# A change to a kernel

A Trainium2 kernel in raw Bass. Each change is traced through the code before it is run; then its result is given, and at the end why.

## The inputs

From the reference program:

~~~python
D_MODEL = 1024
BATCH = 1
SEQ = 512
DEPTH = 1
EPS = 1e-6
HG_HEADS = 8
HG_DK = 128
HG_DV = D_MODEL // HG_HEADS
HG_KW = HG_HEADS * HG_DK
HG_VW = HG_HEADS * HG_DV
HG_CHUNK = 32
CONV_WIDTH = D_MODEL
CONV_K = 31
IN_SIZES = (HG_KW, HG_KW, HG_VW, HG_VW, CONV_WIDTH, CONV_WIDTH, D_MODEL, D_MODEL)
IN_SPLITS = tuple(int(s) for s in np.cumsum(IN_SIZES)[:-1])
N_IN = sum(IN_SIZES)
PEER_HEADS = 8
PEER_NKEYS = 128
PEER_EXPERTS = PEER_NKEYS * PEER_NKEYS
PEER_DQ = 256
PEER_TOPK = 16
PEER_BLOCK = 128
DEPTH_2 = 2
N_MIXERS = 3
HEAD_DIM = 64
BLOCK = 128
D_FF = 4 * D_MODEL
A_HEADS = D_MODEL // HEAD_DIM
A_GROUPS = ((128, 1, 6), (512, 4, 5), (2048, 16, 5))
B_HEADS = D_MODEL // (2 * HEAD_DIM)
C_HEADS = D_MODEL // HEAD_DIM
C_KV_HEADS = 4
C_GROUP = C_HEADS // C_KV_HEADS
GRID_W = 64
ROPE_THETA = 10000.0
AXIS_ROPE_DIM = HEAD_DIM // 2
NUM_BUCKETS = 32
REL_MAX_DISTANCE = 1024
REL_BIAS_HEADS = A_HEADS
_drawn_inputs = setup_inputs
def setup_inputs(seed=0):
    out = dict(first_inputs(seed))
    for name, value in second_inputs(seed + 1).items():
        if name != "x":
            out[name + "_2"] = value
    return out
def setup_inputs(seed=0):
    import zlib
    import numpy as np
    out = dict(_drawn_inputs(seed))
    spreads = {}
    factors = {'ada_b': 2.876,
     'norm1_g': 6.731,
     'hg_norm_g': 8.0,
     'conv_b': 7.927,
     'conv_ln_g': 8.0,
     'conv_ln_b': 8.0,
     'norm2_g': 6.133,
     'norm_mix_g_2': 4.848,
     'norm_final_g_2': 8.237,
     'b_lambda_2': 4.903,
     'b_subln_g_2': 46.441,
     'norm_mlp_g_2': 3.424}
    for name, (base, spread) in spreads.items():
        noise = np.random.default_rng([zlib.crc32(name.encode()), seed]).standard_normal(out[name].shape)
        drawn = base * np.exp(spread * noise) if base else spread * noise
        out[name] = jnp.asarray(drawn.astype(out[name].dtype))
    for name, factor in factors.items():
        out[name] = (out[name] * factor).astype(out[name].dtype)
    return out
~~~

## The kernel

This version passes the check below. Parts that the changes do not touch are left out, as marked.

~~~python
from contextlib import ExitStack, contextmanager
import numpy as np
import concourse.bass as bass
from concourse import mybir
from concourse.alu_op_type import AluOpType as ALU
P = 128
T = 512
D = 1024
KT = D // P
TT = T // P
EPS = 1e-6
HEADS = 8
CONV_K = 31
LEVELS = (64, 32, 16, 8, 4, 2, 1)
PEER_HEADS, NKEYS, TOPK = 8, 128, 16
SLOTS = PEER_HEADS * TOPK
A_HEADS = 16
# ... lines 18 to 25 left out
RING = 4
BANKS = 4
# ... lines 28 to 43 left out
class Steps:
    def __init__(self, eng, sem):
        self.eng, self.sem, self.count, self.regs = eng, sem, 0, []
# ... lines 47 to 51 left out
    def mark(self, ins):
        ins.then_inc(self.sem, 1)
        self.count += 1
    def wait(self):
        self.eng.wait_ge(self.sem, self.value())
    def done(self, ins):
        self.mark(ins)
        self.wait()
    @contextmanager
    def loop(self, n, per):
        at = self.count
        with self.eng.Fori(0, n) as i:
            self.regs.append((i, per))
            yield i
            self.regs.pop()
        assert self.count - at == per, (self.count - at, per)
        self.count = at + n * per
def build(nc, panels, xT, cols, consts, lmask, keysT, oh, rel, blam, outT, gdram, adram, btab, strips_dram):
    F32 = mybir.dt.float32
    U32 = mybir.dt.uint32
    ACT = mybir.ActivationFunctionType
    AX = mybir.AxisListType
    v_, s_, g_, t_ = nc.vector, nc.scalar, nc.gpsimd, nc.tensor
    ctx = ExitStack()
    with ctx:
        def sb(name, shape, dt=F32):
            return ctx.enter_context(nc.sbuf_tensor(name, shape, dt))
        F32R = mybir.dt.float32r
        def both(name, shape):
            with nc.sbuf_tensor(name, shape, F32) as t:
                pass
            return t, ctx.enter_context(nc.sbuf_tensor(name + "_r", shape, F32R))
        def sem(name):
            return ctx.enter_context(nc.semaphore(name))
        ps = ctx.enter_context(nc.psum_tensor("ps", [P, 8, 512], F32))
        hT = sb("hT", [P, KT, T])
        BF16 = mybir.dt.bfloat16
        uT, uT_r = both("uT", [P, KT, T])
# ... lines 90 to 96 stand in the diff
        ones = sb("ones", [P, P])
        act_out = sb("act_out", [P, 1, T])
        rbs = sb("rbs", [35, 16])
        ada = sb("ada", [P, 48])
        small = sb("small", [P, 96])
        with nc.sbuf_tensor("arena", [P, 27520], F32) as arena:
            pass
# ... lines 104 to 110 stand in the diff
            a = arena[:, at:at + n]
            if len(shape) == 1:
                return a
            names = "abcd"[:len(shape)]
            return a.rearrange("p (" + " ".join(names) + ") -> p " + " ".join(names),
                               **{names[k]: shape[k] for k in range(1, len(shape))})
        og, cv, sga, sgb = (view(4096 * n, KT, T) for n in range(4))
        og_r, cv_r, sga_r = parts[:3]
        at = 4096
        ohs = arena[0:35, 20000:22048].rearrange("p (a b) -> p a b", a=2)
        gtab = arena[0:16, 23000:25048].rearrange("p (a b) -> p a b", a=2)
        lm = arena[:, 18944:19968].bitcast(U32).rearrange("p (a b) -> p a b", a=8)
        osc = view(25100, T)
        ulo = part_x
        cvh = part_x
        lam = view(25700, 4, 64)
        lamt = view(25956, 64)
        qb = view(at, 2, T)
        kb = view(at + 1024, 2, T)
        vb = view(at + 2048, 2, TT, P)
        gb = view(at + 3072, 2, T)
        eb = view(at + 4096, T)
        fb = view(at + 4608, T)
        lf = view(at + 5120, T)
        bb = view(at + 5632, T)
        eq = view(at + 6144, T)
        ek = view(at + 6656, T)
        qoff = view(at + 7168, 4, P)
        koff = view(at + 7680, 4, P)
        db = view(at + 8192, 2, T)
        sd = view(at + 9216, 2, TT, P)
        soff = view(at + 10240, 2, 6, P)
        ob = view(at + 11776, T)
        osq = view(at + 12288, T)
        sg = view(16384, 2, T)
        glu = view(16384 + 1024, T + 32)
        mu = view(16384 + 2048, T)
        qpeer = view(0, 16, T)
# ... lines 149 to 156 stand in the diff
        cand = view(24576, 2048)
        oneh = cand
        tops = sb("tops", [P, PEER_HEADS, TOPK])
# ... lines 160 to 169 stand in the diff
        qT, kT = (view(4096 * n, KT, T) for n in range(2))
        qT_r = parts[0]
        vtok = view(8192, TT, D)
        pb = view(12288, 2, 2, TT, T)
        strip = view(20480, 2, STRIP)
        pt = view(22272, 2, TT, T)
        qs = sq[:, 3:5, :]
# ... lines 177 to 183 stand in the diff
        rz = sb("rz", [P, 2, TT])
        mx = sb("mx", [P, 2, TT])
        zt = sb("zt", [P, 2, TT])
        lbt = sb("lbt", [P, 24])
        lamc = sb("lamc", [P, 4])
        subc = sb("subc", [P, 1])
        alb = view(12288, 3, T)
        w_slot = [sem(f"w_slot{i}") for i in range(RING)]
        hi_ready, lo_ready = sem("hi_ready"), sem("lo_ready")
        gemm_done = sem("gemm_done")
        bank_free = [sem(f"bank_free{i}") for i in range(BANKS)]
        x_in, c_in, in_ready = sem("x_in"), sem("c_in"), sem("in_ready")
        dve_step, ones_set = sem("dve_step"), sem("ones_set")
        sq_ready, u_ready = sem("sq_ready"), sem("u_ready")
        stat_done, rs_ms, rs_sqrt = sem("stat_done"), sem("rs_ms"), sem("rs_sqrt")
        silu_c = sem("silu_c")
        strips_out = sem("strips_out")
        tab_done, tab_sb, tab_dram = sem("tab_done"), sem("tab_sb"), sem("tab_dram")
        lb_sem = sem("lb_sem")
        f_ready, lf_ready, b_ready, ek_ready = sem("f_ready"), sem("lf_ready"), sem("b_ready"), sem("ek_ready")
        off_ready, off_done, soff_ready = sem("off_ready"), sem("off_done"), sem("soff_ready")
        d_ready, e_ready, x_ready = sem("d_ready"), sem("e_ready"), sem("x_ready")
        lvl_done, lvl_evac, v_free = sem("lvl_done"), sem("lvl_evac"), sem("v_free")
        o_copied, osq_ready, og_ready = sem("o_copied"), sem("osq_ready"), sem("og_ready")
        cv_ready, mean_done, xc_ready, cvn_ready, cvs_ready = (sem(n) for n in (
            "cv_ready", "mean_done", "xc_ready", "cvn_ready", "cvs_ready"))
# ... lines 210 to 217 stand in the diff
        a_in = [sem(f"a_in{i}") for i in range(4)]
        vt_done, vt_sb = sem("vt_done"), sem("vt_sb")
        g_in = [sem(f"g_in{i}") for i in range(2)]
        hid_ready = [sem(f"hid_ready{i}") for i in range(3)]
        strip_in = [[sem(f"strip_in{s}{i}") for i in range(2)] for s in range(2)]
        att = []
        for s in range(2):
            att.append({n: sem(f"{n}_{s}") for n in (
                "staged", "lg_done", "nm_ready", "p_ready", "pn_ready", "tr_done", "pt_ready", "av_done",
                "o_ready", "oT_ready", "lse")})
        al_ready, alb_done, alb_sb = sem("al_ready"), sem("alb_done"), sem("alb_sb")
        bsq_ready = sem("bsq_ready")
        out_done, carried = sem("out_done"), sem("carried")
        block = ctx.enter_context(nc.Block())
        def col(name, k=0):
            return cc[:, COLS[name] + k:COLS[name] + k + 1]
        @block.sync
        def _(sp):
            for j in range(RING):
                sp.dma_start(ring[:, j], panels[j]).then_inc(w_slot[j], 16)
            with sp.Fori(0, 8 * Q_END // RING - 1) as i:
                for j in range(RING):
                    sp.wait_ge(gemm_done, i * RING + (j + 1))
                    sp.dma_start(ring[:, j], panels[i * RING + (RING + j)]).then_inc(w_slot[j], 16)
            sp.wait_ge(u_ready, 72)
            sp.dma_start(outT, sq[:]).then_inc(out_done, 16)
            sp.wait_ge(out_done, 16)
        @block.tensor
        def _(pe):
            not_split = [8 * Q_HEADS]
            def start_panel(q8, j, split, unit=8):
                if unit == 4:
                    pe.wait_ge(lo_ready, q8 * 4 + (j + 1 - not_split[0]))
                    pe.wait_ge(bank_free[j], q8 * 1 + 0)
                    return
                if split:
# ... lines 254 to 258 left out
            def panel(q8, j, x, n=T, unit=8, ready=None):
# ... lines 260 to 262 left out
                for k in range(KT):
                    if ready:
                        pe.wait_ge(ready[0], ready[1] + k + 1)
                    if split:
                        wh, wl = (w[:, j % RING, k, :] for w in (high_w, ring_r))
                        xh, xl = (part[:, k, :] for part in x)
                        t_.matmul(out, wh, xh, start=(k == 0), stop=False)
                        t_.matmul(out, wh, xl, start=False, stop=False)
                        last = t_.matmul(out, wl, xh, start=False, stop=(k == KT - 1))
                    else:
                        last = t_.matmul(out, ring[:, j % RING, k, :], x[:, k, 0:n], start=(k == 0), stop=(k == KT - 1))
                last.then_inc(gemm_done, 1)
            def panel_tok(q8, j, x):
                start_panel(q8, j, True)
                for tt in range(TT):
                    out = ps[:, j % BANKS, tt * P:(tt + 1) * P]
                    for k in range(KT):
                        wh, wl = (w[:, j % RING, k, :] for w in (high_w, ring_r))
                        xh, xl = (part[:, k, tt * P:(tt + 1) * P] for part in x)
                        t_.matmul(out, xh, wh, start=(k == 0), stop=False)
                        t_.matmul(out, xl, wh, start=False, stop=False)
                        last = t_.matmul(out, xh, wl, start=False, stop=(k == KT - 1))
                last.then_inc(gemm_done, 1)
            def stat(idx, tiles, ready, at):
                if idx:
                    pe.wait_ge(rs_ms, idx)
                for k, tile in enumerate(tiles):
                    pe.wait_ge(ready, at + k + 1)
                    last = t_.matmul(ps[:, 4, :], ones[:], tile, start=(k == 0), stop=(k == len(tiles) - 1))
                last.then_inc(stat_done, 1)
            def normed(r):
                return u_ready, KT * (r + (1 if r else 0))
            def square_sum(r, k):
# ... lines 296 to 298 left out
                ins = t_.matmul(ps[:, 4, :], ones[:], sq[:, k, :], start=(k == 0), stop=(k == KT - 1))
                if k == KT - 1:
                    ins.then_inc(stat_done, 1)
# ... lines 302 to 308 left out
            for tab in range(2):
                for half in range(2):
                    last = t_.matmul(ps[0:16, 4 + 2 * tab + half, :], rbs[:], ohs[:, tab, half * 512:half * 512 + 512],
                                     start=True, stop=True)
            last.then_inc(tab_done, 1)
# ... lines 314 to 317 left out
            cvec = small[:, 0:8].unsqueeze(2)
# ... lines 319 to 321 left out
            def head_off(h):
# ... lines 323 to 325 left out
                t_.matmul(ps[:, 5, 0:P], koff[:, 0, :], qoff[:, 0, :], start=True, stop=True)
                t_.matmul(ps[:, 5, P:2 * P], koff[:, 2, :], qoff[:, 3, :], start=True, stop=True).then_inc(off_done, 1)
                t_.matmul(ps[:, 6, 0:2 * P], koff[:, 3, :], qoff[:, 1:3, :], start=True, stop=True)
                t_.matmul(ps[:, 6, 2 * P:4 * P], koff[:, 1, :], qoff[:, 1:3, :], start=True, stop=True).then_inc(off_done, 1)
            def head_level(h, hh, n):
# ... lines 331 to 337 left out
                for tt in range(TT):
                    if n < 7:
                        a = b = sq[:, n, tt * P:(tt + 1) * P]
                    else:
                        a, b = kb[:, hh, tt * P:(tt + 1) * P], qb[:, hh, tt * P:(tt + 1) * P]
                    last = t_.matmul(ps[:, bank, tt * P:(tt + 1) * P], a, b, start=True, stop=True)
                last.then_inc(lvl_done, 1)
            PAIRS = {(0, 1): 0, (2, 3): 1, (0, 2): 2, (0, 3): 3, (1, 2): 4, (1, 3): 5}
            def head_pv(h, hh):
                pe.wait_ge(soff_ready, h * 2 + 2)
                pe.wait_ge(lvl_evac, h * 8 + 9)
                for j in range(TT):
                    for i in range(j + 1):
                        S = sd[:, hh, j, :] if i == j else soff[:, hh, PAIRS[i, j], :]
                        last = t_.matmul(ps[:, 6, j * P:(j + 1) * P], vb[:, hh, i, :], S, start=(i == 0), stop=(i == j))
                last.then_inc(v_free, 1)
            def head_stat(h):
                pe.wait_ge(rs_ms, h * 1 + RS_HEAD)
                pe.wait_ge(osq_ready, h * 1 + 1)
                t_.matmul(ps[:, 4, :], ones[:], osq[:], start=True, stop=True).then_inc(stat_done, 1)
# ... lines 358 to 383 left out
            with pe.Fori(0, HEADS // 2 - 1) as i:
# ... lines 385 to 407 left out
            with pe.Fori(0, KT - 1) as i:
                for j in range(4, 8):
                    gates_panel(i + Q_GATES, j)
                for j in range(4):
                    gates_panel(i + (Q_GATES + 1), j)
            for j in range(4, 8):
                gates_panel(Q_GATES + KT - 1, j)
            for k in range(KT):
                pe.wait_ge(cv_ready, k + 1)
                last = t_.matmul(ps[:, 5, :], ones[:], cv[:, k, :], start=(k == 0), stop=(k == KT - 1))
            last.then_inc(mean_done, 1)
            for j in range(KT):
                if j == 4:
                    stat(RS_LN, [sq[:, k, :] for k in range(KT)], lnsq_ready, 0)
                panel(Q_WA, j, (uT_r, og_r), ready=None if j else (in_ready, 0))
            for j in range(KT):
                panel(Q_WB, j, (cvh, cv_r), ready=None if j else (in_ready, KT))
            for j in range(KT):
                panel(Q_WOUT, j, (uT_r, sga_r), ready=None if j else (m_ready, 0))
                behind(1, j)
            norm(1)
            for j in range(16):
                panel(Q_WQ + j // 8, j % 8, (uT_r, sq_r), ready=None if j else normed(1))
            for b in range(BANKS):
                pe.wait_ge(bank_free[b], 2 * (Q_WQ + 2))
            pe.wait_ge(ky_in, 16)
            for hp in range(16):
                if hp >= 4:
                    pe.wait_ge(sc_sb, hp - 3)
                for tt in range(TT):
                    last = t_.matmul(ps[:, hp % 4, tt * P:(tt + 1) * P], qpeer[:, hp, tt * P:(tt + 1) * P], ky[:, hp, :],
                                     start=True, stop=True)
                last.then_inc(sc_done, 1)
            pe.wait_ge(sc_sb, 16)
            for tt in range(TT):
                with pe.Fori(0, 3) as i:
# ... lines 444 to 450 stand in the diff
                    for j in range(4):
                        for par in range(2):
                            n = c * 8 + (tt * 32 + 2 * j + par)
# ... lines 454 to 461 stand in the diff
                for j in range(4):
                    panel(i + (2 * Q_PEER + PER_TILE * TT), j, (uT_r, sq_r), unit=4)
            pe.wait_ge(g_evac, 130)
            def up(q, ready=None):
                for j in range(8):
                    panel(q, j, (uT_r, sq_r), ready=None if j else ready)
            def down(s, q, par, g, r=None):
                pe.wait_ge(hid_ready[s], g * 8 + 8)
                for j in range(8):
                    panel(q, j, tuple(hid[par]))
                    if r:
                        behind(r, j)
            def hidden(s, q8, groups):
                up(q8, normed(4 if s == 1 else 6))
                with pe.Fori(0, groups // 2 - 1) as i:
                    up(i * 4 + (q8 + 1))
                    down(s, i * 4 + (q8 + 2), 0, i * 2)
                    up(i * 4 + (q8 + 3))
                    down(s, i * 4 + (q8 + 4), 1, i * 2 + 1)
                e = q8 + 2 * groups - 3
                up(e)
                down(s, e + 1, 0, groups - 2)
                down(s, e + 2, 1, groups - 1, 5 if s == 1 else 7)
            q = Q_PEER + GROUPS
            down(0, q, 0, 0)
            with pe.Fori(0, GROUPS // 2 - 1) as i:
                down(0, i * 2 + (q + 1), 1, i * 2 + 1)
                down(0, i * 2 + (q + 2), 0, i * 2 + 2)
            down(0, q + GROUPS - 1, 1, GROUPS - 1, 2)
            norm(2)
            def attention(s, r, q_qkv, q_wo):
                a = att[s]
                norm(r)
                for j in range(16):
                    panel(q_qkv + j // 8, j % 8, (uT_r, sq_r), ready=None if j else normed(r))
                def token_major(j):
# ... lines 498 to 500 left out
                    for tt in range(TT):
                        last = t_.transpose(ps[:, 4 + j % 2, tt * P:(tt + 1) * P], vf[:, j % 2, tt * P:(tt + 1) * P], ident)
                    last.then_inc(vt_done, 1)
# ... lines 504 to 511 left out
                def logits(n, par, hh):
                    pe.wait_ge(a["staged"], n * 3 + 3)
                    for qt in range(TT):
                        if not (isinstance(n, int) and n * 8 + 4 * hh + qt < 4):
                            pe.wait_ge(a["nm_ready"], n * 8 + (4 * hh + qt - 3))
                        t_.matmul(ps[:, qt, :], qs[64 * hh:64 * hh + 64, par, qt * P:(qt + 1) * P],
                                  ks[64 * hh:64 * hh + 64, par, :], start=True, stop=True).then_inc(a["lg_done"], 1)
                def values(n, par, hh, u, src):
                    for qt in range(TT):
                        pe.wait_ge(a["pn_ready"], u * 4 + (qt + 1))
                        pe.wait_ge(a["pt_ready"], u * 4 + (qt + 1))
                        for kt in range(TT):
                            last = t_.transpose(ps[:, 4 + qt % 2, kt * P:(kt + 1) * P],
                                                pb[:, par, src, qt, kt * P:(kt + 1) * P], ident)
                        last.then_inc(a["tr_done"], 1)
# ... lines 527 to 529 left out
                    for kt in range(TT):
                        last = t_.matmul(ps[:, bank, :], vs[:, par, kt, :], pt[:, hh if s == 0 else par, kt, :],
                                         start=(kt == 0), stop=(kt == TT - 1))
                    last.then_inc(a["av_done"], 1)
                def bstat(u):
                    pe.wait_ge(rs_ms, u * 1 + RS_B)
                    pe.wait_ge(bsq_ready, u * 1 + 1)
                    t_.matmul(ps[:, 7, :], ones[:], sq[:, 0, :], start=True, stop=True).then_inc(stat_done, 1)
                if s == 0:
                    logits(0, 0, 0)
                    with pe.Fori(0, 3) as i:
# ... lines 541 to 556 left out
                    for g in range(3):
                        for qt in range(TT):
                            last = t_.matmul(ps[:, g, qt * P:(qt + 1) * P], wg[:, g, qt:qt + 1].to_broadcast([P, P]), ident,
                                             start=True, stop=True)
                    last.then_inc(alb_done, 1)
                else:
                    logits(0, 0, 0)
                    logits(0, 0, 1)
                    with pe.Fori(0, 3) as i:
# ... lines 566 to 592 left out
        def _(act):
# ... lines 594 to 716 left out
            with act.Fori(0, HEADS // 2 - 2) as i:
# ... lines 718 to 724 left out
            with act.Fori(0, KT) as i:
# ... lines 726 to 730 left out
                for j in range(2, 8):
                    taken(q8, j)
                    if j in (3, 5):
                        dst = sga if j == 3 else sgb
                        s_.activation(dst[:, bass.ds(i, 1), :], ps[:, j % BANKS, :], ACT.Sigmoid).then_inc(bank_free[j % BANKS], 1)
                    else:
                        s_.activation(ada[:, bass.ds(i * 4 + (16 + n), 1)], ps[:, j % BANKS, 0:1], ACT.Identity,
                                      bias=cc[:, bass.ds(i * 4 + (COLS["ada_b"] + 16 + n), 1)]).then_inc(bank_free[j % BANKS], 1)
# ... lines 739 to 770 left out
            act.dma_start(strips_dram, bass.AP(tensor=btab.tensor, offset=P - 1, ap=[[1024, 2 * A_HEADS], [-1, P], [1, STRIP]]))\
# ... lines 772 to 775 left out
            def early(b4, j):
# ... lines 777 to 783 left out
                act.dma_start(adram[bass.ds(b4 * 4 + j, 1)].rearrange("n p t -> p n t"), act_out[:])\
                   .then_inc(a_out, 16)
            with act.Fori(0, TT) as tt:
                with act.Fori(0, 2) as i:
                    for j in range(4):
                        early(tt * PER_TILE + i, j)
                early(tt * PER_TILE + 2, 0)
                early(tt * PER_TILE + 2, 1)
                act.wait_ge(gate_in, tt * 1 + 1)
                s_.activation(slot[:, 2, :], slot[:, 2, :], ACT.Exp).then_inc(gate_exp, 1)
                early(tt * PER_TILE + 2, 2)
                early(tt * PER_TILE + 2, 3)
                act.wait_ge(g_out, tt * 64 + 16)
                with act.Fori(0, 4) as c:
                    for j in range(4):
                        for par in range(2):
                            act.wait_ge(gmm_done, tt * 32 + c * 8 + (2 * j + par + 3))
                            s_.activation(gbuf[:, :, bass.ds(c * 32 + (8 * j + 4 * par), 4)].rearrange("p i t -> p t i"),
                                          ps[:, 6 + par, :].rearrange("p (a b) -> p a b", a=4), ACT.Copy).then_inc(g_evac, 1)
                        early(tt * PER_TILE + c + 3, j)
                act.wait_ge(g_evac, tt * 32 + 34)
                for c in range(4):
                    act.dma_start(gdram[bass.ds(tt, 1), 32 * c:32 * c + 32].rearrange("s i j t -> j (s i) t"),
                                  gbuf[:, 32 * c:32 * c + 32, :]).then_inc(g_out, 16)
            with act.Fori(0, GROUPS - PER_TILE * TT // 2) as i:
                for j in range(4):
                    early(i + PER_TILE * TT, j)
            def gates(g, par):
                for k in range(8):
                    act.dma_start(gi[:, par, k, :].rearrange("p (a t) -> p a t", a=TT),
                                  gdram[:, bass.ds(g * 8 + k, 1)].rearrange("a i j t -> j (i a) t")).then_inc(g_in[par], 16)
            def fetch(m8, j, first=False):
                if not first:
                    act.wait_ge(hid_ready[0], m8 * 8 + (j - 3))
                act.dma_start(gel[:, j % 4:j % 4 + 1, :], adram[bass.ds(m8 * 8 + j, 1)].rearrange("n p t -> p n t")
# ... lines 819 to 831 left out
            def hidden(s, q8, groups):
                up(s, q8, 0, 0, first=True)
                with act.Fori(0, groups // 2 - 1) as i:
# ... lines 835 to 857 left out
            with act.Fori(0, GROUPS - PER_TILE * TT // 2) as i:
# ... lines 859 to 865 left out
            with act.Fori(0, GROUPS // 2 - 2) as i:
# ... lines 867 to 872 left out
            def attention(s, r, q_qkv):
# ... lines 874 to 879 left out
                for j in range(24):
                    taken(q_qkv, j)
                    if j < 8:
                        ins = s_.activation(qT[:, j, :], ps[:, j % BANKS, :], ACT.Copy, scale=0.125)
                    elif j < 16:
                        ins = s_.activation(kT[:, j - 8, :], ps[:, j % BANKS, :], ACT.Copy)
                    else:
                        if j >= 18:
                            act.wait_ge(vt_done, 8 * s + j - 17)
                        ins = s_.activation(vf[:, j % 2, :], ps[:, j % BANKS, :], ACT.Copy)
                    ins.then_inc(bank_free[j % BANKS], 1)
# ... lines 891 to 896 left out
                def strips(u, hh):
                    act.dma_start(strip[:, hh:hh + 1, :], strips_dram[bass.ds(u + s * A_HEADS, 1)].rearrange("u p y -> p u y"))\
# ... lines 899 to 906 left out
                def values(n, par, hh, u):
# ... lines 908 to 912 left out
                    if s == 0:
                        rows = slice(64 * hh, 64 * hh + 64)
                        s_.activation(qT[rows, bass.ds(n, 1), :] if not isinstance(n, int) else qT[rows, n:n + 1, :],
# ... lines 916 to 923 left out
                def stage(n, par):
                    sl = slice(n, n + 1) if isinstance(n, int) else bass.ds(n, 1)
                    s_.activation(qs[:, par:par + 1, :], qT[:, sl, :], ACT.Copy).then_inc(a["staged"], 1)
                    s_.activation(ks[:, par:par + 1, :], kT[:, sl, :], ACT.Copy).then_inc(a["staged"], 1)
                    vsl = slice(n * P, n * P + P) if isinstance(n, int) else bass.ds(n * P, P)
# ... lines 929 to 936 left out
                if s == 0:
                    exps(0, 0, 0)
                    with act.Fori(0, 3) as i:
# ... lines 940 to 957 left out
                    s_.activation(zs[:, 2], zs[:, 1], ACT.Ln).then_inc(a["lse"], 1)
                    act.wait_ge(a["lse"], 3)
                    s_.activation(zs[:, 1], zs[:, 0], ACT.Exp).then_inc(a["lse"], 1)
# ... lines 961 to 963 left out
                else:
                    exps(0, 0, 0)
                    exps(0, 0, 1)
                    with act.Fori(0, 3) as i:
# ... lines 968 to 991 left out
        def _(ve):
# ... lines 993 to 1010 left out
            def split_to(high, low, src):
                S.done(v_.tensor_scalar(high, src, 1.0, None, ALU.mult))
                return v_.tensor_tensor(low, src, high, ALU.subtract)
            def norm(r, gain):
# ... lines 1015 to 1019 left out
                if r in SPLIT_NORM:
                    for k in range(KT):
                        ve.wait_ge(x_high, KT * SPLIT_NORM[r] + k + 1)
                        v_.tensor_tensor((sq_r if r else ulo)[:, k, :], sq[:, k, :], uT_r[:, k, :], ALU.subtract).then_inc(u_ready, 1)
# ... lines 1024 to 1030 left out
            S.done(v_.tensor_tensor(lbt[:, 0:8], l0, lbt[:, 16:24], ALU.subtract))
            v_.tensor_tensor(lbt[:, 8:16], l1, lbt[:, 16:24], ALU.subtract).then_inc(lb_sem, 1)
# ... lines 1033 to 1051 left out
            def seg(x, L):
                y = x.rearrange("p (s w) -> p s w", w=2 * L)
                n = T // (2 * L)
                return y[:, :, 0:L], y[:, :, L:2 * L], y[:, :, L - 1:L].broadcast_to([P, n, L])
# ... lines 1056 to 1058 left out
            def head_gate(t, hh):
                newton(t + RS_HEAD)
                ve.wait_ge(o_copied, t * 1 + 2)
                S.done(v_.scalar_tensor_tensor(out=osc, in0=ob[:], scalar=cc[:, t + COLS["hgn"]:t + COLS["hgn"] + 1] if isinstance(t, int)
                                               else cc[:, bass.ds(t * 1 + COLS["hgn"], 1)], in1=rstd[:],
                                               op0=ALU.mult, op1=ALU.mult))
                to = og[:, t:t + 1, :] if isinstance(t, int) else og[:, bass.ds(t, 1), :]
                v_.tensor_tensor(to, osc.unsqueeze(1), gb[:, hh, :].unsqueeze(1), ALU.mult).then_inc(og_ready, 1)
            def head(h, hh, q8, before=True):
# ... lines 1068 to 1071 left out
                v_.tensor_scalar(fb[:], fb[:], small[:, bass.ds(h * 1 + 16, 1)], small[:, bass.ds(h * 1 + 8, 1)],
# ... lines 1073 to 1076 left out
                for n in range(TT):
                    ins = v_.tensor_tensor_scan(out=bb[:, n * P:(n + 1) * P], data0=ones[:], data1=lf[:, n * P:(n + 1) * P],
                                                initial=0.0, op0=ALU.mult, op1=ALU.add)
                ins.then_inc(b_ready, 1)
                ve.wait_ge(b_ready, h * 1 + 1)
                def differences(n):
                    l, r, m = seg(bb, LEVELS[n])
                    dl, dr, _ = seg(db[:, n % 2, :], LEVELS[n])
                    v_.tensor_tensor(dl, m, l, ALU.subtract)
                    v_.tensor_tensor(dr, r, m, ALU.subtract).then_inc(d_ready, 1)
# ... lines 1087 to 1090 left out
                S.mark(v_.tensor_tensor(qoff[:, 0:2, :], q[:, P:3 * P].rearrange("p (a b) -> p a b", a=2), eq[:, P:3 * P].rearrange("p (a b) -> p a b", a=2), ALU.mult))
                S.mark(v_.tensor_tensor(qoff[:, 3, :], q[:, 3 * P:], eq[:, 3 * P:], ALU.mult))
# ... lines 1093 to 1112 left out
                for n in range(8):
# ... lines 1114 to 1118 left out
                    v_.copy_predicated(sd[:, hh], lm[:, n, :].unsqueeze(1).broadcast_to([P, TT, P]),
                                       ps[:, bank, :].rearrange("p (a b) -> p a b", a=TT)).then_inc(lvl_evac, 1)
            head(0, 0, Q_HEADS, before=False)
            with S.loop(HEADS // 2 - 2, 24) as i:
# ... lines 1123 to 1134 left out
            with S.loop(KT, CONV_K - 1) as i:
# ... lines 1136 to 1140 left out
                c = cv[:, bass.ds(i, 1), :]
                def tap(n):
                    return cc[:, bass.ds(i * CONV_K + (COLS["conv_w"] + n), 1)]
                S.done(v_.tensor_scalar(c, glu[:, 0:T].unsqueeze(1), tap(0), cc[:, bass.ds(i * 1 + COLS["conv_b"], 1)], ALU.mult, ALU.add))
                for n in range(1, CONV_K):
                    ins = v_.scalar_tensor_tensor(out=c, in0=glu[:, n:n + T].unsqueeze(1), scalar=tap(n), in1=c, op0=ALU.mult, op1=ALU.add)
                    if n < CONV_K - 1:
                        S.done(ins)
                    else:
                        ins.then_inc(cv_ready, 1)
# ... lines 1151 to 1156 left out
            for k in range(KT):
                v_.tensor_tensor(cv[:, k, :], cv[:, k, :], mu[:], ALU.subtract).then_inc(xc_ready, 1)
# ... lines 1159 to 1164 left out
                                        op0=ALU.mult, op1=ALU.mult).then_inc(cvn_ready, 1)
                if k % 2:
                    j = 4 + k // 2
                    taken(Q_WA, j)
                    v_.tensor_tensor(sga[:, j, :], sga[:, j, :], ps[:, j % BANKS, :], ALU.mult).then_inc(bank_free[j % BANKS], 1)
            for k in range(KT):
                ve.wait_ge(cvs_ready, k + 1)
                split_to(cvh[:, k, :], cv_r[:, k, :], cv[:, k, :]).then_inc(in_ready, 1)
            for j in range(KT):
                taken(Q_WB, j)
                v_.tensor_tensor(sgb[:, j, :], sgb[:, j, :], ps[:, j % BANKS, :], ALU.mult).then_inc(bank_free[j % BANKS], 1)
                ve.wait_ge(bank_free[j % BANKS], 2 * Q_WB + j // BANKS + 1)
                S.done(v_.tensor_tensor(sga[:, j, :], sga[:, j, :], sgb[:, j, :], ALU.add))
                split_to(uT_r[:, j, :], sga_r[:, j, :], sga[:, j, :]).then_inc(m_ready, 1)
            def residual(q8, j, gain=None):
                taken(q8, j)
                if gain is not None:
                    ins = v_.scalar_tensor_tensor(out=hT[:, j, :], in0=ps[:, j % BANKS, :], scalar=ada[:, gain + j:gain + j + 1],
                                                  in1=hT[:, j, :], op0=ALU.mult, op1=ALU.add)
                else:
                    ins = v_.tensor_tensor(hT[:, j, :], ps[:, j % BANKS, :], hT[:, j, :], ALU.add)
                ins.then_inc(bank_free[j % BANKS], 1)
            for j in range(KT):
                residual(Q_WOUT, j, 16)
            gain_of(1)
            norm(1, lambda k: small[:, 32 + k:33 + k])
            def best(values_of, spare, vals, idx, first=False):
                S.done(v_.max(vals[:, 0:8], values_of))
                v_.max_index(idx[:, 0:8], vals[:, 0:8], values_of)
                S.done(v_.match_replace(spare, vals[:, 0:8], values_of, LOWEST))
                S.done(v_.max(vals[:, 8:16], spare))
                return v_.max_index(idx[:, 8:16], vals[:, 8:16], spare)
            for tt in range(TT):
                for hp in range(16):
                    if tt == 0:
                        ve.wait_ge(sc_sb, hp + 1)
# ... lines 1201 to 1212 stand in the diff
                S.mark(v_.tensor_scalar(piu[:, 0, :], posu[:], 4, None, ALU.logical_shift_right))
                S.done(v_.tensor_scalar(piu[:, 1, :], posu[:], 15, None, ALU.bitwise_and))
                S.done(v_.tensor_copy(pif, piu[:]))
                hix = ix16.rearrange("p (h s) k -> p h s k", s=2)
                for s in range(2):
                    o3 = oneh.rearrange("p (n x) -> p n x", x=TOPK)
                    S.done(v_.tensor_tensor(o3, pif[:, s, :].unsqueeze(2).broadcast_to([P, SLOTS, TOPK]),
                                            iota[:, 0:TOPK].unsqueeze(1).broadcast_to([P, SLOTS, TOPK]), ALU.is_equal))
                    o4 = oneh.rearrange("p (h n x) -> p h n x", h=PEER_HEADS, x=TOPK)
                    S.done(v_.tensor_tensor(o4, o4, hix[:, :, s, :].unsqueeze(2).broadcast_to([P, PEER_HEADS, TOPK, TOPK]), ALU.mult))
                    v_.tensor_reduce(slot[:, s, :], o3, AX.X, ALU.add).then_inc(slot_ready, 1)
                    ve.wait_ge(slot_ready, tt * 3 + (s + 1))
                g3 = slot[:, 2, :].rearrange("p (h k) -> p h k", k=TOPK)
                v_.tensor_tensor(g3, tops[:], tops[:, :, 0:1].broadcast_to([P, PEER_HEADS, TOPK]), ALU.subtract).then_inc(gate_in, 1)
# ... lines 1227 to 1245 stand in the diff
                        ve.wait_ge(g_in[par], g * 64 + (64 if par else 128))
                    other = gi[:, par, j, :]
                else:
                    other = gel[:, j % 4, :]
                if stored:
                    ve.wait_ge(a_in[j % 4], g * 32 + 16 * (j // 4 + 1))
                S.done(v_.tensor_tensor(gel[:, j % 4, :], gel[:, j % 4, :], other, ALU.mult))
                split_to(hid[par][0][:, j, :], hid[par][1][:, j, :], gel[:, j % 4, :]).then_inc(hid_ready[s], 1)
            def up(s, q, g, par):
                for j in range(8):
                    evacuated(q, j)
                    tile(s, g, j, par)
            def down(s, q):
                for j in range(8):
                    residual(q, j, 40 if s == 0 else None)
            def hidden(s, q8, groups):
                up(s, q8, 0, 0)
                with S.loop(groups // 2 - 1, 32) as i:
                    up(s, i * 4 + (q8 + 1), i * 2 + 1, 1)
                    down(s, i * 4 + (q8 + 2))
                    up(s, i * 4 + (q8 + 3), i * 2 + 2, 0)
                    down(s, i * 4 + (q8 + 4))
                e = q8 + 2 * groups - 3
                up(s, e, groups - 1, 1)
                down(s, e + 1)
                down(s, e + 2)
            def stored_down(q, g, par):
                for j in range(8):
                    tile(0, g + 1, j, 1 - par, stored=True)
                    residual(q, j, 40)
            for j in range(8):
                tile(0, 0, j, 0, stored=True)
            q = Q_PEER + GROUPS
            stored_down(q, 0, 0)
            with S.loop(GROUPS // 2 - 1, 32) as i:
                stored_down(i * 2 + (q + 1), i * 2 + 1, 1)
# ... lines 1282 to 1284 left out
            def attention(s, r):
# ... lines 1286 to 1299 left out
                def scale_a(n, par, hh):
# ... lines 1301 to 1306 left out
                    sl = slice(h, h + 1) if isinstance(h, int) else bass.ds(h, 1)
                    v_.tensor_copy(zs[:, 0, sl, :], mx[:, hh, :].unsqueeze(1))
                    S.mark(v_.tensor_copy(zs[:, 1, sl, :], zt[:, hh, :].unsqueeze(1)))
                def combine_b(n, par):
                    for qt in range(TT):
                        ve.wait_ge(a["p_ready"], n * 8 + (4 + qt + 1))
                        S.mark(v_.reciprocal(rz[:, 0, qt:qt + 1], zt[:, 0, qt:qt + 1]))
                        S.done(v_.reciprocal(rz[:, 1, qt:qt + 1], zt[:, 1, qt:qt + 1]))
                        S.mark(v_.tensor_scalar(pb[:, par, 0, qt, :], pb[:, par, 0, qt, :], rz[:, 0, qt:qt + 1], None, ALU.mult))
# ... lines 1316 to 1318 left out
                def out_b(u, par):
# ... lines 1320 to 1322 left out
                    sl = slice(u, u + 1) if isinstance(u, int) else bass.ds(u, 1)
                    split_to(uT_r[:, sl, :], qT_r[:, sl, :], rt.unsqueeze(1)).then_inc(a["oT_ready"], 1)
                if s == 0:
                    with S.loop(4, 4 * 9) as i:
# ... lines 1327 to 1333 left out
                    S.done(v_.tensor_tensor(zs[:, 0], zs[:, 0], zs[:, 2], ALU.add))
                    S.done(v_.tensor_reduce(gm[:, 0, :], zs[:, 0].rearrange("p h q -> p q h"), AX.X, ALU.max))
                    v_.tensor_tensor(zs[:, 0], zs[:, 0], gm[:, 0, :].unsqueeze(1).broadcast_to([P, A_HEADS, TT]), ALU.subtract).then_inc(a["lse"], 1)
                    ve.wait_ge(a["lse"], 4)
                    h0 = 0
                    for g, (_, _, nh) in enumerate(A_GROUPS):
                        S.done(v_.tensor_reduce(wg[:, g, :], zs[:, 1, h0:h0 + nh, :].rearrange("p h q -> p q h"), AX.X, ALU.add))
# ... lines 1341 to 1346 left out
                    v_.tensor_tensor(wg[:], wg[:], gm[:, 2, :].unsqueeze(1).broadcast_to([P, 3, TT]), ALU.mult).then_inc(al_ready, 1)
# ... lines 1348 to 1350 left out
                    for g, (_, _, nh) in enumerate(A_GROUPS):
                        for _ in range(nh):
                            rows = slice(64 * (h % 2), 64 * (h % 2) + 64)
# ... lines 1354 to 1357 left out
                else:
# ... lines 1359 to 1361 left out
                    with S.loop(3, 62) as i:
# ... lines 1363 to 1381 left out
            S.done(v_.tensor_tensor(lamc[:, 2:3], lamc[:, 1:2], lamc[:, 0:1], ALU.subtract))
# ... lines 1383 to 1390 left out
        def _(po):
            for s in (v_free, og_ready, gmm_done, g_evac, att[0]["pt_ready"], att[1]["pt_ready"], att[0]["o_ready"]):
# ... lines 1393 to 1397 left out
            with po.Fori(0, N_SPLIT // RING) as i:
                for j in range(RING):
                    po.wait_ge(hi_ready, i * RING + (j + 1))
                    g_.tensor_tensor(ring_r[:, j], ring[:, j], high_w[:, j], ALU.subtract).then_inc(lo_ready, 1)
def lay_out(inputs):
# ... lines 1403 to 1419 left out
    rest = ada[16:48].reshape(8, 4, P, KT, P)
    seq.append(np.stack([zcb, zca, rest[:, 0], zga, rest[:, 1], zgb, rest[:, 2], rest[:, 3]], 1).reshape(64, P, KT, P))
# ... lines 1422 to 1439 left out
    s_, t_ = np.arange(P)[:, None], np.arange(P)[None, :]
    masks = [((s_ // (2 * L) == t_ // (2 * L)) & (s_ % (2 * L) < L) & (t_ % (2 * L) >= L)) for L in LEVELS] + [s_ == t_]
# ... lines 1442 to 1450 left out
    member = np.zeros((3, A_HEADS), np.float32)
# ... lines 1452 to 1457 left out
    return {
        "panels": panels, "xT": f["x"][0].T.reshape(KT, P, T).transpose(1, 0, 2), "cols": cols, "consts": consts,
        "lmask": lmask, "keysT": keysT, "oh": oh, "rel": np.concatenate([f["rel_bias_2"], member], 0),
        "blam": np.broadcast_to(f["b_lambda_2"].reshape(1, 4, 64), (P, 4, 64)),
    }
def kernel(**inputs):
# ... lines 1464 to 1473 left out
    btab = nc.dram_tensor("btab", [2, A_HEADS, 1024], F32, kind="Internal").ap()
    strips_dram = nc.dram_tensor("strips_dram", [2 * A_HEADS, P, STRIP], F32, kind="Internal").ap()
# ... lines 1476 to 1480 left out
~~~

## The check

Each version is built for the chip and then run in the instruction-level simulator with its race detector on. The run must end, and the outputs must be finite and agree with the reference within bounds. A version can fail by a data race, a semaphore race, a deadlock, NaN or inf, wrong values, a read of memory that it has not written, or a refusal by the build. The simulator fills memory that was never written with NaN and refuses most reads of bytes that still belong to an earlier tile. The race detector takes semaphore waits and drains, with what follows from them, as order. Queue order serves between TensorE's matmuls and transposes, except in the row-tile case below; on another engine it does not order a compute instruction's write after an earlier compute instruction's read, whatever the distance. It also counts as data races, when nothing orders them, two engines on one PSUM bank and 32-partition quadrant, reads included; two matmuls from different row tiles of one tiling mode into one bank and quadrant; and two Pool instructions in which different Q7 cores both read or both write the same 16 partitions, the cores being counted from each operand's start partition. A wait on an engine's compute instruction covers its earlier compute instructions. Most reads of SBUF or PSUM bytes last written under another tensor's name are refused, padding included.

## Change 1, to the kernel above

~~~diff
--- before.py
+++ after.py
@@ -90,7 +90,7 @@
         ring, ring_r = both("ring", [P, RING, KT, P])
         high_w = sb("high_w", [P, RING, KT, P], F32R)
         sq, sq_r = both("sq", [P, KT, T])
-        st = sb("st", [P, 4, T])
+        st, st_r = both("st", [P, 4, T])
         ms, sr, rt, rstd = (st[:, n, :] for n in range(4))
         cc = sb("cc", [P, NCOLS])
         cst = sb("cst", [P, 2 * P])
@@ -104,7 +104,9 @@
         parts = [sb(f"part{n}", [P, KT, T], F32R) for n in range(4)]
         sb("between", [P, 20000 - 4 * KT * T])
         part_x = sb("part_x", [P, KT, T], F32R)
-        sb("rest", [P, 27520 - 20000 - KT * T])
+        sb("between2", [P, 24576 - 20000 - KT * T])
+        alow = sb("alow", [P, 8, P], F32R)
+        sb("rest", [P, 27520 - 24576 - 8 * P])
         ident, iota = cst[:, 0:P], cst[:, P:2 * P]
         def view(at, *shape):
             n = int(np.prod(shape))
@@ -149,8 +151,8 @@
         gbuf = view(8192, NKEYS, P)
         ky = view(8192, 16, P)
         srep = view(26624, P)
-        arng = st[:, 0:2, :].rearrange("p a (b c) -> p (a b) c", c=P)
-        brng = st[:, 2:4, :].rearrange("p a (b c) -> p (a b) c", c=P)
+        ahigh = st_r[:, 0:2, :].rearrange("p a (b c) -> p (a b) c", c=P)
+        bhot = st_r[:, 2:4, :].rearrange("p a (b c) -> p (a b) c", c=P)
         tk = 26752
         sc16, ix16 = view(tk, 16, TOPK), view(tk + 512, 16, TOPK)
         ix16u = arena[:, tk + 256:tk + 512].bitcast(U32).rearrange("p (a b) -> p a b", b=TOPK)
@@ -160,10 +162,11 @@
         posu = sb("posu", [P, SLOTS], U32)
         piu = sb("piu", [P, 2, SLOTS], U32)
         pif = piu[:].rearrange("p a b -> p (a b)").bitcast(F32).rearrange("p (a b) -> p a b", a=2)
-        slot = sb("slot", [P, 3, SLOTS])
-        slotT = sb("slotT", [P, 3, P])
+        slot = sb("slot", [P, 4, SLOTS])
+        gate_high = sb("gate_high", [P, SLOTS], F32R)
+        spare = sb("spare", [P, 2 * P])
         gsum = sb("gsum", [P, PEER_HEADS, 2])
-        crep = slotT[:].rearrange("p a b -> p (a b)")[:, 0:256]
+        crep = spare
         hid = [parts[2 * par:2 * par + 2] for par in range(2)]
         gel = view(16384, 4, T)
         gi = view(18432, 2, KT, T)
@@ -177,7 +180,7 @@
         ks = sq[:, 5:7, :]
         vf = view(22272, 2, T)
         vs = view(26368, 2, TT, P)
-        zs = slot[:, :, 0:A_HEADS * TT].rearrange("p a (b c) -> p a b c", c=TT)
+        zs = slot[:, 0:3, 0:A_HEADS * TT].rearrange("p a (b c) -> p a b c", c=TT)
         wg = sb("wg", [P, 3, TT])
         gm = sb("gm", [P, 4, TT])
         nm = sb("nm", [P, 2, TT])
@@ -210,8 +213,8 @@
         m_ready, lnsq_ready, upre = sem("m_ready"), sem("lnsq_ready"), sem("upre")
         shifted, x_high, warm = sem("shifted"), sem("x_high"), sem("warm")
         sc_done, sc_sb, ky_in = sem("sc_done"), sem("sc_sb"), sem("ky_in")
-        gate_in, gate_exp, slot_ready, slot_tr, slot_sb = (sem(n) for n in (
-            "gate_in", "gate_exp", "slot_ready", "slot_tr", "slot_sb"))
+        gate_in, gate_exp, slot_ready, slot_tr = (sem(n) for n in (
+            "gate_in", "gate_exp", "slot_ready", "slot_tr"))
         hot_ready, gmm_done, g_evac, g_out = (sem(n) for n in (
             "hot_ready", "gmm_done", "g_evac", "g_out"))
         a_out = sem("a_out")
@@ -444,7 +447,7 @@
                     for j in range(4):
                         panel(i + (2 * Q_PEER + PER_TILE * tt), j, (uT_r, sq_r), unit=4)
                 pe.wait_ge(slot_ready, 3 * (tt + 1))
-                for n in range(3):
+                for n in range(4):
                     last = t_.transpose(ps[:, 4, n * P:(n + 1) * P], slot[:, n, :], ident)
                 last.then_inc(slot_tr, 1)
                 with pe.Fori(0, 4) as c:
@@ -454,8 +457,10 @@
                             pe.wait_ge(hot_ready, n * 1 + 1)
                             pe.wait_ge(g_evac, n * 1 + 1)
                             for k in range(4):
-                                last = t_.matmul(ps[:, 6 + par, k * P:(k + 1) * P], brng[:, 4 * par + k, :],
-                                                 arng[:, 4 * par + k, :], start=True, stop=True)
+                                t_.matmul(ps[:, 6 + par, k * P:(k + 1) * P], bhot[:, 4 * par + k, :],
+                                          ahigh[:, 4 * par + k, :], start=True, stop=False)
+                                last = t_.matmul(ps[:, 6 + par, k * P:(k + 1) * P], bhot[:, 4 * par + k, :],
+                                                 alow[:, 4 * par + k, :], start=False, stop=True)
                             last.then_inc(gmm_done, 1)
                         panel(c + (2 * Q_PEER + PER_TILE * tt + 3), j, (uT_r, sq_r), unit=4)
             with pe.Fori(0, 2 * GROUPS - PER_TILE * TT) as i:
@@ -1201,12 +1206,12 @@
                     ins = best(qpeer[:, hp, tt * P:(tt + 1) * P], srep[:], sc16[:, hp, :], ix16u[:, hp, :])
                 S.done(ins)
                 S.done(v_.tensor_copy(ix16[:], ix16u[:]))
+                if tt:
+                    ve.wait_ge(gmm_done, 32 * tt + 2)
                 hsc = sc16.rearrange("p (h s) k -> p h s k", s=2)
                 S.done(v_.tensor_tensor(cand.rearrange("p (h i j) -> p h i j", h=PEER_HEADS, i=TOPK),
                                         hsc[:, :, 0, :].unsqueeze(3).broadcast_to([P, PEER_HEADS, TOPK, TOPK]),
                                         hsc[:, :, 1, :].unsqueeze(2).broadcast_to([P, PEER_HEADS, TOPK, TOPK]), ALU.add))
-                if tt:
-                    ve.wait_ge(hot_ready, tt * 32)
                 for h in range(PEER_HEADS):
                     S.mark(best(cand[:, 256 * h:256 * h + 256], crep[:], tops[:, h, :], posu[:, h * TOPK:(h + 1) * TOPK]))
                 S.wait()
@@ -1227,19 +1232,24 @@
                 ve.wait_ge(gate_exp, tt * 1 + 1)
                 S.done(v_.tensor_reduce(gsum[:, :, 0], g3, AX.X, ALU.add))
                 S.done(v_.reciprocal(gsum[:, :, 1], gsum[:, :, 0]))
-                v_.tensor_tensor(g3, g3, gsum[:, :, 1:2].broadcast_to([P, PEER_HEADS, TOPK]), ALU.mult).then_inc(slot_ready, 1)
+                S.done(v_.tensor_tensor(slot[:, 3, :].rearrange("p (h k) -> p h k", k=TOPK), g3,
+                                        gsum[:, :, 1:2].broadcast_to([P, PEER_HEADS, TOPK]), ALU.mult))
+                S.done(v_.tensor_scalar(gate_high[:], slot[:, 3, :], 1.0, None, ALU.mult))
+                S.mark(v_.tensor_scalar(slot[:, 2, :], gate_high[:], 1.0, None, ALU.mult))
+                v_.tensor_tensor(slot[:, 3, :], slot[:, 3, :], gate_high[:], ALU.subtract).then_inc(slot_ready, 1)
                 ve.wait_ge(slot_tr, tt * 1 + 1)
-                v_.tensor_copy(slotT[:], ps[:, 4, 0:3 * P].rearrange("p (a b) -> p a b", a=3)).then_inc(slot_sb, 1)
-                ve.wait_ge(slot_sb, tt * 1 + 1)
-                with ve.Fori(0, 16) as i:
+                slotP = ps[:, 4, :].rearrange("p (a b) -> p a b", a=4)
+                with S.loop(16, 6) as i:
                     for par in range(2):
                         ve.wait_ge(gmm_done, i * 2 + (tt * 32 + par + 1))
-                        for k in range(4):
-                            t = i * 8 + (4 * par + k)
-                            ins = v_.tensor_scalar(arng[:, 4 * par + k, :], iota[:], slotT[:, 0, bass.ds(t, 1)],
-                                                   slotT[:, 2, bass.ds(t, 1)], ALU.is_equal, ALU.mult)
-                            ins = v_.tensor_scalar(brng[:, 4 * par + k, :], iota[:], slotT[:, 1, bass.ds(t, 1)], None, ALU.is_equal)
-                        ins.then_inc(hot_ready, 1)
+                        four = slice(4 * par, 4 * par + 4)
+                        def of_slots(n):
+                            return slotP[:, n, bass.ds(i * 8 + 4 * par, 4)].unsqueeze(2).broadcast_to([P, 4, P])
+                        keys = iota.unsqueeze(1).broadcast_to([P, 4, P])
+                        S.mark(v_.tensor_tensor(ahigh[:, four, :], keys, of_slots(0), ALU.is_equal))
+                        S.done(v_.tensor_tensor(bhot[:, four, :], keys, of_slots(1), ALU.is_equal))
+                        S.done(v_.tensor_tensor(alow[:, four, :], ahigh[:, four, :], of_slots(3), ALU.mult))
+                        v_.tensor_tensor(ahigh[:, four, :], ahigh[:, four, :], of_slots(2), ALU.mult).then_inc(hot_ready, 1)
             def tile(s, g, j, par, stored=False):
                 if s == 0:
                     if j == 0:
~~~

### Trace

1. The hunks in order.
- `st` becomes `both("st", ...)`, adding an F32R tensor `st_r` over the same bytes.
- The arena cover gains `between2` and `alow` (F32R, 8×128 words at 24576); `rest` shrinks.
- `arng`/`brng` (views of `st`) become `ahigh`/`bhot` (views of `st_r`).
- `slot` grows to 4 rows; `slotT` goes; `gate_high` (F32R) and `spare` arrive; `crep = spare`.
- `zs` uses `slot[:, 0:3]`.
- Semaphore `slot_sb` is removed.
- TensorE transposes 4 slot rows into bank 4.
- Gate matmuls become pairs (start/stop) into banks 6 and 7.
- VectorE: the `hot_ready` wait goes; a `gmm_done` wait is placed before the `cand` write.
- The gate is split into high (`slot[:, 2]`) and low (`slot[:, 3]`).
- The one-hot loop reads `ps[:, 4]` directly, as `S.loop(16, 6)`.

2. Space. The cover is 16384 + 3616 + 4096 + 480 + 1024 + 1920 = 27520 words, equal to the arena. Outside it: `slot` +512 B, `slotT` −1536 B, `gate_high` +512 B, `spare` +1024 B, net +512 B per partition. `st_r` reuses the freed bytes of `st`. The total cannot be formed, since lines fixing `NCOLS` are left out.

3. Do `alow` and `cand` collide? `cand = view(24576, 2048)` covers 24576–26623; `alow` covers 24576–25599.
- `cand` reads before `alow` writes: the last use is `tensor_reduce(slot[:, s, :], o3, ...)`, followed by `ve.wait_ge(slot_ready, tt * 3 + (s + 1))`. The `alow` writes come later on VectorE, so that wait orders them.
- `alow` reads before the next `cand` write: the wait is `gmm_done >= 32 * tt + 2`. `gmm_done` is in the Pool list of pre-set semaphores; the amount is left out, but `g_evac, 130` = 128 + 2 and the unchanged `i * 2 + (tt * 32 + par + 1)` wait (value 1 on the first trip, before any matmul) fit a base of 2. For tt=1 the value 34 means all 32 groups of tile 0 finished; for tt=3, 98 means 96 groups. The write is ordered.
- Names: `cand` is rewritten whole under `arena` before `best` reads it; `alow[:, four]` is written under `alow` before its matmul.

4. Can the new wait deadlock? Group n needs `hot_ready >= n+1`, which VectorE has already issued in tile tt−1, and `g_evac >= n+1`, which ScalarE gives after `gmm_done`. None of these depend on VectorE work in tile tt. The removed wait `hot_ready, tt * 32` is implied, because matmul group 32tt−1 waited for that value.

5. Gate split.
- `slot[:, 3] = g3 * gsum` ends in `S.done`; `gate_high` is copied from it with `S.done`.
- `slot[:, 2, :]` is then written. Its last reader was the multiply, already waited on.
- The subtract reads `slot[:, 3]` and `gate_high`, both complete, and increments `slot_ready`. A wait on it covers the earlier marked write of `slot[:, 2]`. The count stays 3 per tile, matching `3 * (tt + 1)`.
- Tile tt+1 rewrites `slot` only after `ve.wait_ge(slot_tr, tt + 1)`, so the transposes have read it.
- The `S.mark` has no wait of its own, but counts only accumulate and the next `S.done` waits for the total.

6. Bank 4 now has a long-lived VectorE reader. Does TensorE or ScalarE touch it meanwhile? Panels use banks `j % BANKS`, 0–3; gate matmuls use 6 and 7; ScalarE reads 6/7 and, by the printed pattern, panel banks (`early` is partly left out). The transposes fill 4×128 = 512 columns, one bank, all four rows written. The transposes of tile tt+1 wait `slot_ready >= 3(tt+2)`, incremented by VectorE instructions after the loop, which cover the earlier reads. After tt=3, the next bank 4 writer on TensorE (`behind(2, j)`, `norm(2)`) follows group 127, which waited `hot_ready >= 128`, the last reader. No conflict.

7. The one-hot loop by hand. Marks per par: `S.mark`, `S.done`, `S.done` = 3, so 6 per trip, as `S.loop(16, 6)` asserts.
- i=0, par=0: wait `gmm_done >= 32tt+1`; columns 0–3; rows 0–3 of `ahigh`, `bhot`, `alow`.
- i=0, par=1: columns 4–7, rows 4–7.
- i=7, par=0, tt=0: group 14, wait 15, so groups 0–12 finished; group 12 last read rows 0–3.
- i=15, par=1: columns 124–127, inside 128.
- The `S.done` after `bhot` covers the `ahigh` mark, so `alow` reads finished data. The `S.done` after `alow` orders its read of `ahigh` before the in-place multiply. `hot_ready` sits on the last instruction and covers all three tiles.

8. Operand legality. Each new `tensor_tensor` has one PSUM input and one SBUF input; the Trainium skill, PSUM — Partial Sum Buffer, allows one PSUM tensor input to a VectorE instruction and reads at element alignment, so a register offset in fp32 words is aligned. Outputs go to SBUF. Both matmul operands are F32R, written by VectorE as F32R. The third and fourth instructions read F32R as a VectorE input, the form of `split_to`; the Trainium skill does not say whether a register-offset PSUM source with a zero-step broadcast is accepted by the builder.

9. Accumulation bits. For each k the start matmul clears the bank's bits and writes columns k·128 onward; the second matmul follows at once and adds on those columns. The next k clears bits only, and finished columns keep their data. No group is open across another start.

10. Do `st` and `st_r` cross names?
- Before PEER: `norm(1)` uses `ms`, `sr`, `rt`, `rstd`; the first `st_r` write follows many `S.done` waits on VectorE and the chain through `u_ready` and `sc_sb`.
- After PEER: `st` holds `st_r` data. Every view must be rewritten before a read. `newton` and the norm bodies are left out. The former one-hot writes destroyed the same contents, so a correct result already needed `ms`, `sr`, `rt`, `rstd` rewritten before use in `norm(2)`.
- Those rewrites follow TensorE statistics issued after the last gate matmul, so the reads of `ahigh` and `bhot` are done.

11. Do the bytes of `alow` get read later under `arena`? `gi = view(18432, 2, KT, T)` spans 18432–26623 and is filled by DMA in `gates` before `tile` reads it behind `g_in`. ScalarE issues those DMAs after waiting `gmm_done` up to 96 + 24 + 6 + 1 + 3 = 130, the last group, so the `alow` reads precede them. `pt` and `vf` from 22272 are produced before use. `gbuf` ends at 8192 + 16384 = 24576, just short of `alow`.

12. Values. One-hot entries 0 and 1 are exact in F32R. `slot[:, 2]` holds the rounded gate and `slot[:, 3]` the remainder, so `ahigh + alow` restores the gate up to rounding of the small part. `spare` is written by `match_replace` before `max` reads it; `zs` keeps its shape.

13. Weighing. No printed line yields a race, a deadlock or a foreign-name read. The riskiest new access is the `cand` write over `alow`, closed by `ve.wait_ge(gmm_done, 32 * tt + 2)`; next is the bank 4 read, closed by `slot_tr` and `slot_ready`. The remaining risk is a build refusal over the dynamic broadcast PSUM operand, registers or the extra 512 B. The forecast is a pass.

Verdict before the run: it passes the check (chance of passing: 72 in 100).

### Result

The version passed the check.

## Why change 1 passed

A near version read memory that it had not written, or went out of bounds:

~~~text
RuntimeError: Attempt to read data for sbuf tensor slot (id: 36) accessed memory that's potentially conflicting with
  - slot_r (line 83, 
~~~

From that version to this one:

~~~diff
--- before.py
+++ after.py
@@ -152,5 +152,4 @@
         ky = view(8192, 16, P)
         srep = view(26624, P)
-        arng = st[:, 0:2, :].rearrange("p a (b c) -> p (a b) c", c=P)
         ahigh = st_r[:, 0:2, :].rearrange("p a (b c) -> p (a b) c", c=P)
         bhot = st_r[:, 2:4, :].rearrange("p a (b c) -> p (a b) c", c=P)
@@ -164,5 +163,6 @@
         piu = sb("piu", [P, 2, SLOTS], U32)
         pif = piu[:].rearrange("p a b -> p (a b)").bitcast(F32).rearrange("p (a b) -> p a b", a=2)
-        slot, slot_r = both("slot", [P, 4, SLOTS])
+        slot = sb("slot", [P, 4, SLOTS])
+        gate_high = sb("gate_high", [P, SLOTS], F32R)
         spare = sb("spare", [P, 2 * P])
         gsum = sb("gsum", [P, PEER_HEADS, 2])
@@ -1235,6 +1235,7 @@
                 S.done(v_.tensor_tensor(slot[:, 3, :].rearrange("p (h k) -> p h k", k=TOPK), g3,
                                         gsum[:, :, 1:2].broadcast_to([P, PEER_HEADS, TOPK]), ALU.mult))
-                S.done(v_.tensor_scalar(slot_r[:, 2, :], slot[:, 3, :], 1.0, None, ALU.mult))
-                v_.tensor_tensor(slot[:, 3, :], slot[:, 3, :], slot[:, 2, :], ALU.subtract).then_inc(slot_ready, 1)
+                S.done(v_.tensor_scalar(gate_high[:], slot[:, 3, :], 1.0, None, ALU.mult))
+                S.mark(v_.tensor_scalar(slot[:, 2, :], gate_high[:], 1.0, None, ALU.mult))
+                v_.tensor_tensor(slot[:, 3, :], slot[:, 3, :], gate_high[:], ALU.subtract).then_inc(slot_ready, 1)
                 ve.wait_ge(slot_tr, tt * 1 + 1)
                 slotP = ps[:, 4, :].rearrange("p (a b) -> p a b", a=4)
@@ -1248,6 +1249,6 @@
                         S.mark(v_.tensor_tensor(ahigh[:, four, :], keys, of_slots(0), ALU.is_equal))
                         S.done(v_.tensor_tensor(bhot[:, four, :], keys, of_slots(1), ALU.is_equal))
-                        S.done(v_.tensor_tensor(alow[:, four, :], arng[:, four, :], of_slots(3), ALU.mult))
-                        v_.tensor_tensor(ahigh[:, four, :], arng[:, four, :], of_slots(2), ALU.mult).then_inc(hot_ready, 1)
+                        S.done(v_.tensor_tensor(alow[:, four, :], ahigh[:, four, :], of_slots(3), ALU.mult))
+                        v_.tensor_tensor(ahigh[:, four, :], ahigh[:, four, :], of_slots(2), ALU.mult).then_inc(hot_ready, 1)
             def tile(s, g, j, par, stored=False):
                 if s == 0:
~~~

The change holds because each rounded value is read under the name that wrote it. The deciding rule is the check's own: most reads of SBUF or PSUM bytes last written under another tensor's name are refused.

The easiest place to break it is the gate split. The near version declared `slot, slot_r = both("slot", [P, 4, SLOTS])`, two names over the same bytes. It wrote the rounded gate to `slot_r[:, 2, :]`, and the next instruction, the subtract, read `slot[:, 2, :]`. The message names that pair of tensors, `slot` and `slot_r`, but no instruction. The subtract is likely the one, since the transposes of `slot[:, n, :]` wait on the `slot_ready` increment it carries. The `S.done` between the two gave order, which does not change the name.

This version rounds into a separate tensor, `gate_high`, and the subtract reads `gate_high[:]`. The line `S.mark(v_.tensor_scalar(slot[:, 2, :], gate_high[:], 1.0, None, ALU.mult))` copies the value back under `slot`, so all four transposed rows were last written as `slot`. The wait on `slot_ready` covers that copy.

In the one-hot loop, `ahigh` is likewise written and read as `st_r`. The chip: not run.

The trace in hindsight. Step 5 decided it, but it tested only order in the gate split and never asked under which name `slot[:, 2, :]` is written and read. Step 13 ranked the `cand` write over `alow` as riskiest; no run shows that failing.

Step 8 is false at "Each new `tensor_tensor` has one PSUM input": that holds for the four in the loop, while the two in the gate split read only SBUF.

The sums 27520, +512 B, 34, 98 and 130 recount correctly.

Steps 3 (base of 2), 6 (`early`, `behind`), 10 (norm bodies) and 11 (calls of `gates`) rested on left-out lines. The pass settles the build doubts of steps 2, 8 and 13: space, registers, the broadcast PSUM operand.

To carry over. When a change rounds a value through an F32R alias made by `both`, list every later reader of those bytes and check that each uses the name that last wrote them; a semaphore wait orders the read but does not satisfy the check's name rule.
